# A change to a kernel

A Trainium2 kernel in Tile for eight cores. Each change is traced through the code before it is run; then its result is given, and at the end why.

## The inputs

From the reference program:

~~~python
D_MODEL = 1024
BATCH = 1
SEQ = 512
DEPTH = 1
CHUNK = 64
EPS = 1e-6
GMLP_BLOCK = 128
GMLP_GROUPS = 4
GMLP_GROUP_DIM = 128
GMLP_WIDTH = GMLP_GROUPS * GMLP_GROUP_DIM
HG_HEADS = 8
HG_DK = 128
HG_DV = D_MODEL // HG_HEADS
HG_WIDTH = HG_HEADS * HG_DK
HG_VWIDTH = HG_HEADS * HG_DV
N_BRANCH = 2
D_FF = 4 * D_MODEL
IN_SPLITS = (GMLP_WIDTH, GMLP_WIDTH, HG_WIDTH, HG_WIDTH, HG_VWIDTH, HG_VWIDTH, D_MODEL, D_MODEL)
IN_COLS = sum(IN_SPLITS)
DEPTH_2 = 2
N_A = DEPTH_2 // 2
N_B = DEPTH_2 - N_A
N_HEADS = 16
HEAD_DIM = D_MODEL // N_HEADS
CONV_W = 3
D_FF_2 = 2816
Q_BLOCK = 128
_drawn_inputs = setup_float32
def setup_float32(seed=0):
    out = dict(first_inputs(seed))
    for name, value in second_inputs(seed + 1).items():
        if name != "x":
            out[name + "_2"] = value
    return out
def setup_float32(seed=0):
    import zlib
    import numpy as np
    out = dict(_drawn_inputs(seed))
    spreads = {}
    factors = {'gmlp_ln_g': 3.265,
     'gmlp_ln_b': 8.0,
     'gmlp_bs': 2.757,
     'hg_norm_g': 2.942,
     'attn_norm_2': 3.383,
     'ffn_norm_2': 5.384,
     'kv_norm_2': 28.985,
     'k_norm_2': 31.997,
     'q_norm_2': 27.439}
    for name, (base, spread) in spreads.items():
        noise = np.random.default_rng([zlib.crc32(name.encode()), seed]).standard_normal(out[name].shape)
        drawn = base * np.exp(spread * noise) if base else spread * noise
        out[name] = __import__('jax').numpy.asarray(drawn.astype(out[name].dtype))
    for name, factor in factors.items():
        out[name] = (out[name] * factor).astype(out[name].dtype)
    return out
def setup_inputs():
    return {k: jnp.asarray(v).astype(jnp.bfloat16) for k, v in setup_float32(0).items()}
~~~

## The kernel

This version passes the check below. Parts that the changes do not touch are left out, as marked.

~~~python
import concourse.bass as bass
from concourse import mybir
F32 = mybir.dt.float32
F16 = mybir.dt.float16
BF = mybir.dt.bfloat16
ACT = mybir.ActivationFunctionType
OP = mybir.AluOpType
AX = mybir.AxisListType
RG = [list(range(8))]
ALL8 = ("core_a", "core_b", "hbm")
EPS = 1e-6
def input_shard_spec():
# ... lines 13 to 33 left out
SEGS = ((0, 256), (256, 256))
# ... lines 35 to 38 left out
def weave(lag, a, b):
    for _ in range(lag):
        next(a, None)
    live = [a, b]
    while live:
        for g in list(live):
            try:
                next(g)
            except StopIteration:
                live.remove(g)
class Seg:
    def __init__(self, i, t0, W, prev):
        self.i, self.t0, self.W, self.prev = i, t0, W, prev
        self.NT, self.NC = W // 128, W // 32
        self.tiles = range(t0 // 128, (t0 + W) // 128)
class Kern:
    def __init__(self, tc, ins, out, es):
        self.tc, self.nc, self.ins, self.out, self.es = tc, tc.nc, ins, out, es
        self.uid = 0
        op = lambda n, **k: es.enter_context(tc.tile_pool(name=n, bufs=1, **k))
        self.cp, self.wp, self.agp, self.rot = op("const"), op("weights"), op("ag"), op("rot")
        self.pp = op("ps", space=bass.MemoryType.PSUM)
    def id(self):
        self.uid += 1
        return self.uid
    def a(self, s, shape, dt, name):
        return self.ap_.tile(shape, dt, name="%s_%d" % (name, s.i))
    def r2(self, s, shape, dt, tag):
        return self.ap_.tile(shape, dt, name="%s_%d" % (tag, self.id()), tag=tag, bufs=len(SEGS))
    def xt(self, s):
        return self.rot.tile([128, s.W], F32, name="xres_%d" % self.id(), tag="xres", bufs=5)
    def r(self, shape, dt, tag="t"):
        n = 1
# ... lines 72 to 81 stand in the diff
        for j in range(n):
            self.mm(out, wfn(j), rfn(j), j == 0, j == n - 1)
    def act(self, out, in_, f, **kw):
        return self.nc.scalar.activation(out, in_, f, **kw)
    def tt(self, out, a, b, op, eng=None):
        return (eng or self.nc.vector).tensor_tensor(out, a, b, op)
    def stt(self, out, in0, s, in1, op0, op1):
        return self.nc.vector.scalar_tensor_tensor(out, in0, s, in1, op0, op1)
    def ts(self, out, in0, s1, op0, s2=None, op1=OP.bypass, eng=None):
        return (eng or self.nc.vector).tensor_scalar(out, in0, s1, s2, op0, op1)
    def agt(self, shape, dt, tag):
        pool = self.ap_ if tag in ("fin", "agm") else self.agp
        return pool.tile(shape, dt, name="%s_%d" % (tag, self.id()), tag=tag, bufs={"ag": 5, "fin": 4, "agm": 1}.get(tag, 2))
    def gather(self, s, srcs, stream):
        outs = [self.agt([src.shape[0], 8] + list(src.shape[1:]), dt, tag) for src, dt, tag in srcs]
        with self.tc.collective(replica_groups=RG, shared_outs=[o[:] for o in outs], sems=len(srcs), stream="%s%d" % (stream, s.i)) as cc:
            incs = [cc.remote_dma_broadcast_einops(o[:], src, remote_sem=sem, repeat="R p f -> S p R f")
                    for o, (src, _, _), sem in zip(outs, srcs, cc.sems)]
            for o, inc, sem in zip(outs, incs, cc.sems):
                cc.wait_inc(sem, inc, acquire=[o[:]])
        return outs
# ... lines 103 to 109 left out
    def later(self, src, shape, name, parts=None):
        t = self.wp.tile(shape, BF, name=name)
        for dst, sr in (parts(t) if parts else [(t[:], src)]):
            self.pending.append((t, dst, sr))
        return t
    def pump(self, n=1):
        for t, dst, src in self.pending[:n]:
            self.nc.vector.memset(dst[0:1, 0:1] if len(dst.shape) == 2 else dst[0:1, 0:1, 0:1], 0.0)
            self.nc.sync.dma_start(dst, src, allow_slow_non_contiguous=dst.shape[-1] < 16)
        del self.pending[:n]
    def table(self, name):
        self.nc.scalar.preload_act_table_set(name)
    def load(self, src, shape, name, pool=None):
        t = (pool or self.wp).tile(shape, BF, name=name)
        self.nc.sync.dma_start(t[:], src)
        return t
    def consts(self):
        nc, cp = self.nc, self.cp
        self.idf = cp.tile([128, 128], F32, name="idf")
        nc.gpsimd.memset(self.idf[:], 0.0)
        nc.gpsimd.affine_select(out=self.idf[:], in_=self.idf[:], compare_op=OP.not_equal, fill=1.0, base=0,
# ... lines 131 to 145 stand in the diff
        nc.vector.memset(self.onesb[:], 1.0)
        self.onerow = cp.tile([128, 256], F32, name="onerow")
        nc.vector.memset(self.onerow[:], 1.0)
    def consts2(self):
        nc, cp = self.nc, self.cp
        self.tri = cp.tile([128, 32], F32, name="tri")
        nc.gpsimd.memset(self.tri[:], 1.0)
        for r in range(4):
            s = slice(32 * r, 32 * r + 32)
            nc.gpsimd.affine_select(out=self.tri[s, :], in_=self.tri[s, :], compare_op=OP.is_ge, fill=0.0, base=0,
                                    pattern=[[1, 32]], channel_multiplier=-1)
        self.cmask = cp.tile([128, 128], BF, name="cmask")
# ... lines 158 to 160 left out
        self.blk = cp.tile([128, 128], BF, name="blk")
# ... lines 162 to 164 left out
        self.sel = cp.tile([2, 2, 128], F32, name="sel")
        nc.gpsimd.tensor_copy(self.sel[:], self.idf[0:2, 0:2].unsqueeze(2).to_broadcast([2, 2, 128]))
    def loads(self):
        nc, ins = self.nc, self.ins
        b1 = self.ap_
# ... lines 170 to 174 left out
        pid = self.pid = nc.sync.partition_id()
# ... lines 176 to 181 left out
        self.wzv = win(512, 64, "wzv")
        self.wzu = win(0, 64, "wzu")
# ... lines 184 to 186 left out
        p = self.ps((128, 8), BF)
        nc.tensor.transpose(p[:], gm8[:], self.idb[0:8, 0:8])
        self.g_mix = self.cp.tile([128, 8], F32, name="g_mix")
        nc.vector.tensor_copy(self.g_mix[:], p[:])
        vr = self.vr = self.cp.tile([64, 128], BF, name="vrow")
        nc.vector.memset(vr[:], 0.0)
        d = lambda r, n, src, c0=0, c1=128: nc.sync.dma_start(vr[r:r + n, c0:c1], src)
        d(0, 1, ins["hg_norm_g"][0:1, :])
        d(1, 1, ins["norm_ffn"][0:1, :])
        d(2, 1, ins["final_norm"][:].unsqueeze(0))
        d(3, 1, ins["attn_norm_2"][0:1, bass.ds(pid * 128, 128)])
        d(4, 2, ins["ffn_norm_2"][:, :])
        d(6, 3, ins["a_conv_2"][0])
# ... lines 200 to 214 stand in the diff
        self.xown = self.load(ins["x"][0, :, bass.ds(pid * 128, 128)].rearrange("(t p) c -> p t c", p=128), [128, 4, 128], "xown", b1)
        self.wupa = self.load(ins["w_up_a"][0].rearrange("(j p) n -> p j n", p=64), [64, 8, 128], "wupa")
        self.wupb = self.std("w_up_b", 1024, 128)
        self.wout = self.std("w_out", 1024, 128)
        self.wff1 = self.std("w_ff1", 1024, 512)
        self.pending = []
        w2 = ins["w_ff2"][0].rearrange("(j p) n -> p j n", p=128)
        self.wff2 = self.later(None, [128, 4, 1024], "wff2", lambda t: [(t[:, 0:2], w2[:, 0:2]), (t[:, 2:4], w2[:, 2:4])])
        ai = ins["a_w_in_2"]
        self.wain = [self.later(ai[0, :, bass.ds(pid * 128 + 1024 * i, 128)].rearrange("(j p) n -> p j n", p=128), [128, 8, 128], "wain%d" % i) for i in range(3)]
        self.waout = self.later(ins["a_w_out_2"][0].rearrange("(j p) n -> p j n", p=128), [128, 8, 128], "waout")
        self.wup, self.wdn = [], []
        self.ffw(0)
    def loads1(self):
        nc, b1, vr, ws = self.nc, self.ap_, self.vr, self.ws
        p = self.ps((128, 64), BF)
        nc.tensor.transpose(p[:], vr[:], self.idb[0:64, 0:64])
        vc = self.cp.tile([128, 64], F32, name="vcol")
        nc.vector.tensor_copy(vc[:], p[:])
        c = lambda i, n=128: vc[0:n, i:i + 1]
        self.g_hg, self.g_ffn, self.g_fin = c(0), c(1), c(2)
# ... lines 236 to 242 stand in the diff
        self.g_ffn_h = self.cp.tile([128, 1], F32, name="g_ffn_h")
        self.ts(self.g_ffn_h[:], c(1), 0.5, OP.mult)
        self.g_ffn_h = self.g_ffn_h[:]
        self.gfa = self.cp.tile([128, 1], F32, name="gfa")
        self.tt(self.gfa[:], c(2), c(3), OP.mult)
        wtp = self.ps((128, 128), BF)
        nc.tensor.transpose(wtp[:], ws[:], self.idb[:])
# ... lines 250 to 255 stand in the diff
        nc, pid = self.nc, self.pid
        fu, fd = self.ins["ffn_w_up_2"], self.ins["ffn_w_down_2"]
        self.wup.append([self.later(fu[l, :, bass.ds(pid * 352 + 2816 * i, 352)].rearrange("(j p) n -> p j n", p=128), [128, 8, 352], "wup%d%d" % (l, i)) for i in range(2)])
        self.wdn.append(self.later(None, [128, 3, 1024], "wdn%d" % l, lambda t: [
            (t[:, 0:2, :], fd[l, 0:256, :].rearrange("(j p) n -> p j n", p=128)), (t[0:96, 2, :], fd[l, 256:352, :])]))
    def loads2(self):
        nc, ins, pid = self.nc, self.ins, self.pid
        kv, qg = ins["w_kvf_2"], ins["b_w_qg_2"]
        ld = lambda src, n, c: self.later(src[:, bass.ds(pid * 128 + c, 128)].rearrange("(j p) n -> p j n", p=128), [128, 8, 128], n)
        raw = {"k": ld(kv, "wk", 0), "v": ld(kv, "wv", 1024), "q": ld(qg[0], "wq", 0), "g": ld(qg[0], "wg", 1024)}
# ... lines 266 to 291 stand in the diff
        n = len(srcs)
        p = self.ps((128, s.NT * n))
        for i, (src, sc) in enumerate(srcs):
            sq = self.r([128, s.W], BF, "sq")
            if sc is None:
                self.act(sq[:], src, ACT.Square)
            else:
                self.act(sq[:], src, ACT.Square, scale=sc)
            for t in range(s.NT):
                self.mm(p[:, s.NT * i + t:s.NT * i + t + 1], sq[:, 128 * t:128 * t + 128], self.onesb[:, 0:1], True, True)
        o = self.r([128, s.NT * n], F32, "st_own")
        self.nc.vector.tensor_copy(o[:], p[:])
        return o
    def scaled_x(self, s, g):
        xg = self.r([128, s.W], F32, "xg")
        self.act(xg[:], s.x[:], ACT.Copy, scale=g)
        return xg
    def send(self, s, p, half, g, xg, more=()):
        h = self.r([128, s.W], F16, "hsend")
        xn = self.xt(s)
        if g is None:
            self.tt(h[:], p, s.x[:], OP.add)
        else:
            self.stt(h[:], p, g, xg[:], OP.mult, OP.add)
        if half:
            self.stt(xn[:], p, 0.5, s.x[:], OP.mult, OP.add)
        else:
            self.tt(xn[:], p, s.x[:], OP.add)
        s.x = xn
        st = self.own_stats(s, [(xn[:], None)] + [(xn[:], m) for m in more])
        s.h, s.ss = self.gather(s, [(h[:], F16, "ag"), (st[:], F32, "stag")], "m")
    def sums(self, s):
        ss = self.r([128, s.ss.shape[2]], F32, "st_sum")
        self.nc.vector.tensor_reduce(ss[:], s.ss[:].rearrange("p r t -> p t r"), axis=AX.X, op=OP.add)
        return ss
    def rb(self, s):
        s.r4 = self.rstd(self.sums(s)[:], 1024, s.NT)
        return self.bcast(s, s.r4[:])
# ... lines 330 to 333 left out
    def b1_in(self, s):
        nc = self.nc
        ss = self.r([128, s.NT], F32, "ss1")
# ... lines 337 to 342 left out
        s.r1 = self.rstd(ss[:], 1024, s.NT)
    def b1_dh(self, s):
        r1 = s.r1
# ... lines 346 to 349 left out
    def b1_hT(self, s):
        dh = s.dh
        hT = s.hT = self.a(s, [128, 8, s.W], F16, "hT")
        for j in range(8):
# ... lines 354 to 359 left out
            else:
                self.ts(hT[:, j, :], p[:], self.g_mix[:, j:j + 1], OP.mult)
    def proj(self, s, w, m=128):
        o = self.ps((m, s.W))
        self.kmm(o[:], lambda j: w[:, j, :], lambda j: s.hT[:, j, :], 8)
        return o
    def tproj(self, s, w, n):
        o = self.ps((128, s.NT, n))
        for t in range(s.NT):
            for j in range(8):
                self.mm(o[:, t, :], s.hT[:, j, 128 * t:128 * t + 128], w[:, j, :], j == 0, j == 7)
        return o
    def b1_proj(self, s):
        nc, W, NT = self.nc, s.W, s.NT
        zf = self.proj(s, self.wzf)
        zfc = s.zfc = self.a(s, [128, W], F32, "zfc")
        self.ts(zfc[:], zf[:], -40.0, OP.max)
        zq = self.proj(s, self.wzq)
        zqc = s.zqc = self.a(s, [128, W], F32, "zqc")
        self.ts(zqc[:], zq[:], -40.0, OP.max)
        zi = self.tproj(s, self.wzi, 128)
# ... lines 381 to 390 stand in the diff
        self.act(s.tga[:], ga[:], ACT.Tanh, scale=0.5)
    def b1_gb(self, s):
        gb = self.proj(s, self.wgb)
        s.tgb = self.a(s, [128, s.W], F32, "tgb")
        self.act(s.tgb[:], gb[:], ACT.Tanh, scale=0.5)
    def b1_zo(self, s):
        zo = self.proj(s, self.wzo)
        s.zoc = self.a(s, [128, s.W], F32, "zoc")
        self.ts(s.zoc[:], zo[:], -40.0, OP.max)
    def b1_x(self, s):
        p = self.ps((128, s.W), BF)
        for k, t in enumerate(s.tiles):
            self.nc.tensor.transpose(p[:, 128 * k:128 * k + 128], self.xown[:, t, :], self.idb[:])
        s.x = self.xt(s)
        self.act(s.x[:], p[:], ACT.Copy)
    def softplus_neg(self, s, z, name):
        e = self.r([128, s.W], F32, "spe")
        self.act(e[:], z, ACT.Exp, scale=-1.0)
        L = self.a(s, [128, s.W], F32, name)
        self.act(L[:], e[:], ACT.Ln, bias=1.0)
        return L
    def hg_pre(self, s):
        nc, W, NC, zfc, zqc = self.nc, s.W, s.NC, s.zfc, s.zqc
# ... lines 414 to 429 left out
        qt = s.qt = self.a(s, [128, W], F32, "qt")
# ... lines 431 to 435 left out
        yield
        kt0 = self.r([128, W], F32, "kt0")
        self.act(kt0[:], kx[:], ACT.Exp, scale=-1.0)
        kt = s.kt = self.a(s, [128, W], F32, "kt")
        self.ts(kt[:], kt0[:], 1e18, OP.min)
        dm = self.r([128, NC], F32, "dm")
        if s.prev:
            self.tt(dm[:, 0:1], s.prev.C3[:, s.prev.NC - 1, 15:16], C3[:, 0, 15:16], OP.subtract)
        else:
            nc.vector.memset(dm[:, 0:1], 0.0)
        self.tt(dm[:, 1:NC], C3[:, 0:NC - 1, 15], C3[:, 1:NC, 15], OP.subtract)
        s.dd = self.a(s, [128, NC], F32, "dd")
        self.act(s.dd[:], dm[:], ACT.Exp)
        s.qh = self.a(s, [128, W], F32, "qh")
        self.tt(v3(s.qh), v3(qt), s.dd[:].unsqueeze(2).to_broadcast([128, NC, 32]), OP.mult)
    def hg_core(self, s):
        nc, W, NT, NC = self.nc, s.W, s.NT, s.NC
        kt, qt, v, dd = s.kt, s.qt, s.v, s.dd
        kTp = self.ps((128, W))
# ... lines 455 to 484 stand in the diff
        op_ = self.ps((128, W))
        for t in range(NT):
            self.mm(op_[:, 128 * t:128 * t + 128], v[:, t, :], Abd[:, t, :], True, False)
            for r in range(4):
                c = 4 * t + r
# ... lines 490 to 499 stand in the diff
        lo = self.r([128, W], F32, "lo")
        self.act(lo[:], oss[:], ACT.Ln, scale=1.0 / 128, bias=self.epsc[:])
        ea = self.r([128, W], F32, "ea")
# ... lines 503 to 510 stand in the diff
    def gmlp(self):
        nc, gv = self.nc, self.gv
        st = self.r([128, 2, 4], F32, "lnst")
        nc.vector.tensor_reduce(st[:, 0, :], gv[:], axis=AX.X, op=OP.add)
        gsq = self.r([128, 4, 64], F32, "gsq")
        self.tt(gsq[:], gv[:], gv[:], OP.mult)
        nc.vector.tensor_reduce(st[:, 1, :], gsq[:], axis=AX.X, op=OP.add)
        (self.stg,) = self.gather(self.all, [(st[:].rearrange("p a b -> p (a b)"), F32, "stag")], "g")
    def gmlp2(self):
        nc, NT, gv = self.nc, 4, self.gv
        ln = self.r([128, 2 * NT], F32, "lnsum")
        nc.vector.tensor_reduce(ln[:], self.stg[:].rearrange("p r s -> p s r"), axis=AX.X, op=OP.add)
        mu = self.r([128, NT], F32, "mu")
        self.ts(mu[:], ln[:, 0:NT], 1.0 / 512, OP.mult)
        m2 = self.r([128, NT], F32, "m2")
        self.tt(m2[:], mu[:], mu[:], OP.mult)
        var = self.r([128, NT], F32, "var")
        self.stt(var[:], ln[:, NT:2 * NT], 1.0 / 512, m2[:], OP.mult, OP.subtract)
# ... lines 529 to 547 stand in the diff
    def b1_up(self, s):
        W = s.W
        ya = self.ps((128, W))
        self.kmm(ya[:], lambda j: self.wupa[:, j, :], lambda j: self.gmag[:, j, s.t0:s.t0 + W], 8)
        ma = self.r([128, W], F32, "ma")
        self.stt(ma[:], s.tga[:], 1.0, ya[:], OP.add, OP.mult)
        yb = self.ps((128, W))
        self.kmm(yb[:], lambda j: self.wupb[:, j, :], lambda j: s.oag[:, j, :], 8)
        mb2 = self.r([128, W], F32, "mb2")
        self.stt(mb2[:], s.tgb[:], 1.0, yb[:], OP.add, OP.mult)
        mix = self.r([128, W], F16, "mix")
        self.tt(mix[:], ma[:], mb2[:], OP.add)
        (s.mag,) = self.gather(s, [(mix[:], F16, "ag")], "m")
    def b1_out(self, s):
        s.xg = self.scaled_x(s, self.g_ffn)
        xo = self.ps((128, s.W))
        self.kmm(xo[:], lambda j: self.wout[:, j, :], lambda j: s.mag[:, j, :], 8)
        self.send(s, xo[:], True, self.g_ffn_h, s.xg)
# ... lines 566 to 570 left out
    def ff(self, s):
        W, h = s.W, s.h
        a = self.a(s, [128, 4, W], F16, "ffact")
        ps = []
        for m in range(4):
            if m == 3:
                rb = self.rb(s)
# ... lines 578 to 586 left out
    def ff2(self, s):
        W, a = s.W, s.ffa
        parts = self.r2(s, [128, 8, W], F16, "parts")
        for d in range(8):
            p = self.ps((128, W))
            self.kmm(p[:], lambda j: self.wff2[:, j, 128 * d:128 * d + 128], lambda j: a[:, j, :], 4)
            self.evac(d, parts[:, d, :], p[:])
        s.o = self.a2a(s, parts[:], s.W, F16, "ag")
    def ff_rs(self, s):
        p = self.rs(s)
        self.send(s, p[:], False, self.gfa[:], self.scaled_x(s, self.gfa[:]), more=[self.g_fin])
    def l0_in(self, s):
        nc, W, NT, h = self.nc, s.W, s.NT, s.h
        p = {}
        for i in (1, 2, 0):
            p[i] = self.ps((128, W))
            self.kmm(p[i][:], lambda j: self.wain[i][:, j, :], lambda j: h[:, j, :], 8)
            if i == 2:
                cs = self.r([128, W], F32, "cs")
                self.act(cs[:], p[1][:], ACT.Copy)
# ... lines 607 to 622 stand in the diff
        bs = self.r([128, W], F32, "bs_")
        self.tt(bs[:], p[0][:], rr[:], OP.mult)
        cvo = self.r([128, W], F32, "cvo")
        self.conv(s, ch, self.cv_a, cvo[:], 128)
# ... lines 627 to 636 stand in the diff
        else:
            self.nc.vector.memset(dst, 0.0)
    def conv(self, s, src, taps, out, n):
        W = s.W
        t0 = self.r([128, W], F32, "cv0")
        self.act(t0[0:n, :], src[0:n, 2:2 + W], ACT.Copy, scale=taps[2][0:n, :])
        t1 = self.r([128, W], F32, "cv1")
# ... lines 644 to 650 stand in the diff
    def ffn(self, s, l):
        nc, W, h = self.nc, s.W, s.h
        g = self.a(s, [128, 3, W], F16, "ffg%d" % l)
        wa, wg = self.wup[l]
        am = self.r2(s, [128, 3, 2 + W], F32, "am")
        for m, n in ((slice(0, 2), 128), (2, 96)):
            self.halo(s, am[0:n, m, 0:2], s.prev and s.prev.am[0:n, m, s.prev.W:s.prev.W + 2])
        s.am = am
        N = (128, 128, 96)
        def up(w, m):
            p = self.ps((N[m], W))
# ... lines 662 to 686 stand in the diff
        parts = self.r2(s, [128, 8, W], F16, "parts")
        dn = self.wdn[l]
        for d in range(8):
            p = self.ps((128, W))
            for m in range(3):
                n = 128 if m < 2 else 96
                self.mm(p[:], dn[0:n, m, 128 * d:128 * d + 128], g[0:n, m, :], m == 0, m == 2)
            self.evac(d, parts[:, d, :], p[:])
# ... lines 695 to 701 stand in the diff
        self.kn = A([128, 512], F16, name="kn")
        self.vs = A([128, 4, 128], F16, name="vs")
    def l1_proj(self, s):
# ... lines 705 to 723 stand in the diff
        fz = self.r([2, W], F32, "fz")
        self.tt(fz[:], pf[:], rb[0:2, :], OP.mult)
        fz2 = self.r([2, W], F32, "fz2")
        self.ts(fz2[:], fz[:], self.bf_c, OP.add, -40.0, OP.max)
        fe = self.r([2, W], F32, "fe")
        self.act(fe[:], fz2[:], ACT.Exp, scale=-1.0)
        fl = self.r([2, W], F32, "fl")
        self.act(fl[:], fe[:], ACT.Ln, bias=1.0)
        z = self.r([128, 2, W], F32, "zkq")
        self.tt(z[:], pkq[:], rb[:].unsqueeze(1).to_broadcast([128, 2, W]), OP.mult)
        sq = self.r([128, 2, W], BF, "sq")
        self.act(sq[:], z[:], ACT.Square)
        p = self.ps((128, 2 * W))
        self.mm(p[:], self.blk[:], sq[:].rearrange("p a b -> p (a b)"), True, True)
        yield
        c = s.c = self.a(s, [2, W], F32, "cc")
        init = s.prev.c[:, s.prev.W - 1:s.prev.W] if s.prev else 0.0
        nc.vector.tensor_tensor_scan(c[:], self.onerow[0:2, 0:W], fl[:], init, OP.mult, OP.add)
# ... lines 742 to 765 left out
    def l1_score(self, s):
        nc = self.nc
        s.P = []
        for k, i in enumerate(s.tiles):
            for hd in range(2):
                hs = slice(64 * hd, 64 * hd + 64)
# ... lines 772 to 778 left out
                nm = self.r([128, 1], F32, "sN")
# ... lines 780 to 784 left out
    def l1_att(self, s):
# ... lines 786 to 801 left out
        for k, i in enumerate(s.tiles):
            q = slice(128 * k, 128 * k + 128)
            ot = self.ps((128, 128))
            for hd in range(2):
                hs = slice(64 * hd, 64 * hd + 64)
# ... lines 807 to 810 left out
    def l1_out(self, s):
        xg = self.scaled_x(s, self.g_f[1])
# ... lines 813 to 815 left out
    def down_last(self, s):
        nc, g, dn, NT = self.nc, s.g, self.wdn[1], s.NT
# ... lines 818 to 831 left out
    def finish(self, s):
# ... lines 833 to 839 left out
    def build(self):
        segs = []
        for i, (t0, W) in enumerate(SEGS):
            segs.append(Seg(i, t0, W, segs[-1] if segs else None))
        def each(*fs):
            for f in fs:
                for s in segs:
                    f(s)
        with self.tc.manual_schedule():
            self.table("natural_log_exp_and_others")
            self.consts()
            with self.tc.tile_pool(name="b1", bufs=1, reuse_waits="tile") as self.ap_:
                self.loads()
                each(self.b1_in)
                each(self.b1_dh, self.b1_hT)
                self.consts2()
                self.gv = self.ap_.tile([128, 4, 64], F32, name="gv")
                self.u = self.ap_.tile([64, 512], F32, name="u")
                A, B = segs
# ... lines 859 to 912 stand in the diff
~~~

## The check

Each version is built for the chip and then run in the instruction-level simulator with its race detector on. The run must end, and the outputs must be finite and agree with the reference within bounds. A version can fail by a data race, a semaphore race, a deadlock, NaN or inf, wrong values, a read of memory that it has not written, or a refusal by the build. The simulator fills memory that was never written with NaN and refuses most reads of bytes that still belong to an earlier tile. Tile gives a tile its slot at its first write; tiles of one tag take their slots in the order in which the code first writes them, while other ready work may be reordered; a deadlock over slots is found when the kernel is built.

## Change 1, to the kernel above

~~~diff
--- before.py
+++ after.py
@@ -72,10 +72,13 @@
         for d in shape[1:]:
             n *= d
         by = n * mybir.dt.size(dt)
-        cls, bufs = ("w2k", 8) if by > 1024 else ("w1k", 16) if by > 512 else ("w5h", 8) if by > 64 else ("tiny", 24)
+        cls, bufs = ("w2k", 8) if by > 1024 else ("w1k", 24) if by > 512 else ("w5h", 8) if by > 64 else ("tiny", 24)
         return self.rot.tile(shape, dt, name="%s_%d" % (tag, self.id()), tag=cls, bufs=bufs)
     def ps(self, shape, dt=F32):
-        return self.pp.tile(list(shape), dt, name="ps_%d" % self.id(), tag="ps", bufs=8)
+        return self.pp.tile(list(shape), dt, name="ps_%d" % self.id(), tag="ps", bufs=7)
+    def warm(self, n):
+        for _ in range(n):
+            self.mm(self.wps[:], self.idb[:], self.wrow[:], True, True)
     def mm(self, out, lhsT, rhs, start, stop):
         return self.nc.tensor.matmul(out, lhsT, rhs, start=start, stop=stop)
     def kmm(self, out, wfn, rfn, n):
@@ -131,15 +134,15 @@
                                 pattern=[[-1, 128]], channel_multiplier=1)
         self.nhalf = cp.tile([128, 8], F32, name="nhalf")
         nc.gpsimd.memset(self.nhalf[:], -0.5)
-        self.nexp = cp.tile([128, 8], F32, name="nexp")
-        nc.gpsimd.memset(self.nexp[:], -0.5)
-        nc.gpsimd.memset(self.nexp[:, 2 * (SEGS[0][1] // 128):8], -1.0)
         self.epsc = cp.tile([128, 1], F32, name="epsc")
         nc.vector.memset(self.epsc[:], EPS)
         self.idb = cp.tile([128, 128], BF, name="idb")
         nc.vector.tensor_copy(self.idb[:], self.idf[:])
         self.idh = cp.tile([128, 128], F16, name="idh")
         nc.vector.tensor_copy(self.idh[:], self.idf[:])
+        self.wrow = cp.tile([128, 512], BF, name="wrow")
+        nc.gpsimd.memset(self.wrow[:], 1.0)
+        self.wps = self.pp.tile([128, 512], F32, name="wps", tag="warm", bufs=1)
         self.onesf = cp.tile([128, 128], F32, name="onesf")
         nc.vector.memset(self.onesf[:], 1.0)
         self.onesb = cp.tile([128, 128], BF, name="onesb")
@@ -200,15 +203,14 @@
         for m in range(3):
             n = 128 if m < 2 else 96
             d(9 + 6 * m, 6, ins["ffn_conv_2"][:, :, 128 * m:128 * m + n].rearrange("l i c -> (l i) c"), 0, n)
-        d(27, 8, ins["kv_norm_2"][:].rearrange("(j p) -> j p", p=128))
-        d(35, 8, ins["attn_norm_2"][1, :].rearrange("(j p) -> j p", p=128))
+        d(27, 1, ins["kv_norm_2"][bass.ds(pid * 128, 128)].unsqueeze(0))
+        d(28, 1, ins["attn_norm_2"][1:2, bass.ds(pid * 128, 128)])
         d(43, 1, ins["b_f_2"][:].unsqueeze(0), 0, 2)
+        d(46, 1, ins["gmlp_ln_g"][0:1, :], 0, 64)
+        d(47, 1, ins["gmlp_ln_b"][0:1, :], 0, 64)
         for h in range(2):
             d(44, 1, ins["k_norm_2"][:].unsqueeze(0), 64 * h, 64 * h + 64)
             d(45, 1, ins["q_norm_2"][0:1, :], 64 * h, 64 * h + 64)
-        self.lnraw = b1.tile([128, 2, 64], BF, name="lnraw")
-        nc.sync.dma_start(self.lnraw[:, 0, :], ins["gmlp_ln_g"][0:1, :].to_broadcast([128, 64]))
-        nc.sync.dma_start(self.lnraw[:, 1, :], ins["gmlp_ln_b"][0:1, :].to_broadcast([128, 64]))
         self.bsrow = b1.tile([64, 128], BF, name="bsrow")
         nc.sync.dma_start(self.bsrow[:], ins["gmlp_bs"][0, 0:1, :].to_broadcast([64, 128]))
         ws = self.ws = self.load(ins["gmlp_ws"][0, 0], [128, 128], "ws", b1)
@@ -236,7 +238,7 @@
         self.g_f = [c(4), c(5)]
         self.cv_a = [c(6 + i) for i in range(3)]
         self.cv_f = [[[c(9 + 6 * m + 3 * l + i) for i in range(3)] for m in range(3)] for l in range(2)]
-        self.g_kv, self.g_q1 = vc[:, 27:35], vc[:, 35:43]
+        self.g_kvo, self.g_q1o = c(27), c(28)
         self.bf_c, self.kn_c = c(43, 2), c(44)
         self.qn_c = self.cp.tile([128, 1], F32, name="qn_c")
         self.ts(self.qn_c[:], c(45), 0.125, OP.mult)
@@ -250,6 +252,11 @@
         self.wsT = b1.tile([128, 128], BF, name="wsT")
         nc.vector.tensor_copy(self.wsT[:], wtp[:])
         nc.vector.memset(self.wsT[64:128, 0:64], 0.0)
+        rsp = self.ps((64, 128))
+        self.mm(rsp[:], self.onesb[:, 0:64], self.wsT[:], True, True)
+        self.ln_g = c(46, 64)
+        self.lnD = b1.tile([64, 128], F32, name="lnD")
+        self.stt(self.lnD[:], rsp[:], c(47, 64), self.bsrow[:], OP.mult, OP.add)
     def std(self, n, K, cols, pool=None):
         return self.load(self.ins[n][0].rearrange("(j p) n -> p j n", p=128), [128, K // 128, cols], "w_" + n, pool)
     def ffw(self, l):
@@ -266,26 +273,22 @@
         raw["f"] = self.later(kv[:, bass.ds(pid * 2 + 2048, 2)].rearrange("(j p) n -> p j n", p=128), [128, 8, 2], "wf")
         self.wbout = self.later(ins["b_w_out_2"][0].rearrange("(j p) n -> p j n", p=128), [128, 8, 128], "wbout")
         self.ffw(1)
-        self.raw = raw
-    def fold(self, names):
-        for nm in names:
-            w, g = self.raw[nm], self.g_q1 if nm in "qg" else self.g_kv
-            n = w.shape[2]
-            o = self.wp.tile([128, 8, n], F16, name="fold_" + nm)
-            self.tt(o[:], w[:], g.unsqueeze(2).to_broadcast([128, 8, n]), OP.mult)
-            self.fw[nm] = o
+        self.fw = raw
     def rstd(self, ss, n, w):
         t = self.r([128, w], F32, "rs_t")
         self.ts(t[:], ss, 1.0 / n, OP.mult, EPS, OP.add)
         r = self.r([128, w], F32, "rs_r")
         self.nc.gpsimd.tensor_tensor(r[:], t[:], self.nhalf[:, 0:w], OP.pow)
         return r
-    def bcast(self, s, r4, dest=None):
+    def bcast_ps(self, s, r4):
         dg = self.r([128, s.NT, 128], F32, "diag")
         self.tt(dg[:], self.idf[:].unsqueeze(1).to_broadcast([128, s.NT, 128]), r4.unsqueeze(2).to_broadcast([128, s.NT, 128]), OP.mult)
         p = self.ps((128, s.W))
         self.mm(p[:], self.onesf[:], dg[:].rearrange("p a b -> p (a b)"), True, True)
-        o = dest or self.r([128, s.W], F32, "rbc")
+        return p
+    def bcast(self, s, r4):
+        p = self.bcast_ps(s, r4)
+        o = self.r([128, s.W], F32, "rbc")
         self.act(o[:], p[:], ACT.Copy)
         return o
     def own_stats(self, s, srcs):
@@ -381,10 +384,16 @@
         v = s.v = self.a(s, [128, NT, 128], F32, "v")
         self.act(v[:], zi[:], ACT.Copy)
     def b1_zvu(self, s):
-        zv = self.tproj(s, self.wzv, 64)
-        self.act(self.gv[:, s.t0 // 128:s.t0 // 128 + s.NT, :], zv[:], ACT.Gelu)
-        zu = self.proj(s, self.wzu, 64)
-        self.act(self.u[:, s.t0:s.t0 + s.W], zu[:], ACT.Gelu)
+        W, NT = s.W, s.NT
+        z = self.ps((128, 512))
+        s.zv, s.zu = z[:, 0:64 * NT].rearrange("p (t c) -> p t c", t=NT), z[0:64, 64 * NT:64 * NT + W]
+        for t in range(NT):
+            for j in range(8):
+                self.mm(s.zv[:, t, :], s.hT[:, j, 128 * t:128 * t + 128], self.wzv[:, j, :], j == 0, j == 7)
+        self.kmm(s.zu, lambda j: self.wzu[:, j, :], lambda j: s.hT[:, j, :], 8)
+    def b1_gelu(self, s):
+        self.act(self.gv[:, s.t0 // 128:s.t0 // 128 + s.NT, :], s.zv, ACT.Gelu)
+        self.act(self.u[:, s.t0:s.t0 + s.W], s.zu, ACT.Gelu)
     def b1_ga(self, s):
         ga = self.proj(s, self.wga)
         s.tga = self.a(s, [128, s.W], F32, "tga")
@@ -455,30 +464,33 @@
         for t in range(NT):
             nc.tensor.transpose(kTp[:, 128 * t:128 * t + 128], kt[:, 128 * t:128 * t + 128], self.idf[:])
         kT = self.a(s, [128, W], F32, "kT")
-        self.act(kT[:], kTp[:], ACT.Copy)
-        T = s.T = self.a(s, [128, NC, 128], F32, "T")
-        last = (lambda c: s.prev.T[:, s.prev.NC - 1, :] if c == 0 else T[:, c - 1, :])
+        nc.vector.tensor_copy(kT[:], kTp[:])
         kvp = [self.ps((128, NT, 128)) for _ in range(4)]
         for t in range(NT):
             for r in range(4):
                 q = slice(32 * r, 32 * r + 32)
                 self.mm(kvp[r][:, t, :], kT[q, 128 * t:128 * t + 128], v[q, t, :], True, True)
+        A = self.ps((128, NT, 32))
+        for c in range(NC):
+            t, r = c // 4, c % 4
+            self.mm(A[32 * r:32 * r + 32, t, :], kt[:, 32 * c:32 * c + 32], qt[:, 32 * c:32 * c + 32], True, True)
+        Abd = self.a(s, [128, NT, 128], F32, "Abd")
+        nc.gpsimd.memset(Abd[:], 0.0)
+        s.kvp, s.Asc, s.Abd = kvp, A, Abd
+    def hg_state(self, s):
+        nc, NT, NC, dd, kvp, A, Abd = self.nc, s.NT, s.NC, s.dd, s.kvp, s.Asc, s.Abd
+        T = s.T = self.a(s, [128, NC, 128], F32, "T")
+        last = (lambda c: s.prev.T[:, s.prev.NC - 1, :] if c == 0 else T[:, c - 1, :])
         for c in range(NC):
             t, r = c // 4, c % 4
             if c == 0 and not s.prev:
                 nc.vector.tensor_copy(T[:, 0, :], kvp[0][:, 0, :])
             else:
                 self.stt(T[:, c, :], last(c), dd[:, c:c + 1], kvp[r][:, t, :], OP.mult, OP.add)
-        A = self.ps((128, NT, 32))
-        for c in range(NC):
-            t, r = c // 4, c % 4
-            self.mm(A[32 * r:32 * r + 32, t, :], kt[:, 32 * c:32 * c + 32], qt[:, 32 * c:32 * c + 32], True, True)
-        Abd = self.a(s, [128, NT, 128], F32, "Abd")
-        nc.gpsimd.memset(Abd[:], 0.0)
         for r in range(4):
             q = slice(32 * r, 32 * r + 32)
             self.tt(Abd[q, :, q], A[q, :, :], self.tri[q, :].unsqueeze(1).to_broadcast([32, NT, 32]), OP.mult)
-        s.Abd, s.last = Abd, last
+        s.last = last
     def hg_out(self, s):
         nc, W, NT, NC = self.nc, s.W, s.NT, s.NC
         v, Abd, last = s.v, s.Abd, s.last
@@ -490,10 +502,10 @@
                 if c or s.prev:
                     self.mm(op_[:, 32 * c:32 * c + 32], last(c), s.qh[:, 32 * c:32 * c + 32], False, r == 3)
         yield
-        osb = self.a(s, [128, W], F32, "osb")
-        nc.vector.tensor_copy(osb[:], op_[:])
         osq = self.r([128, W], BF, "sq")
         self.act(osq[:], op_[:], ACT.Square)
+        og = self.r([128, W], F32, "ogx")
+        self.stt(og[:], op_[:], self.g_hg, s.zoc[:], OP.mult, OP.mult)
         yield
         oss = self.ps((128, W))
         self.mm(oss[:], self.onesb[:], osq[:], True, True)
@@ -503,8 +515,6 @@
         self.stt(ea[:], lo[:], 0.5, s.Lo[:], OP.mult, OP.add)
         eb = self.r([128, W], F32, "eb")
         self.act(eb[:], ea[:], ACT.Exp, scale=-1.0)
-        og = self.r([128, W], F32, "ogx")
-        self.stt(og[:], osb[:], self.g_hg, s.zoc[:], OP.mult, OP.mult)
         of = self.r([128, W], F16, "of")
         self.tt(of[:], og[:], eb[:], OP.mult)
         (s.oag,) = self.gather(s, [(of[:], F16, "ag")], "m")
@@ -529,19 +539,17 @@
         self.mu, self.rl = mu, self.rstd(var[:], 1.0, NT)
     def gmlp3(self):
         nc, NT, gv, mu, rl = self.nc, 4, self.gv, self.mu, self.rl
-        n1 = self.r([128, NT, 64], F32, "n1")
+        nmr = self.r([128, NT], F32, "nmr")
+        self.stt(nmr[:], mu[:], -1.0, rl[:], OP.mult, OP.mult)
+        n1 = self.r([128, NT, 64], F16, "n1")
         for t in range(NT):
-            self.ts(n1[:, t, :], gv[:, t, :], mu[:, t:t + 1], OP.subtract, rl[:, t:t + 1], OP.mult)
-        n2 = self.r([128, NT, 64], F32, "n2")
-        self.tt(n2[:], n1[:], self.lng[:, 0:1, :].to_broadcast([128, NT, 64]), OP.mult)
-        vn = self.r([128, NT, 64], F16, "vn")
-        self.tt(vn[:], n2[:], self.lng[:, 1:2, :].to_broadcast([128, NT, 64]), OP.add)
+            self.act(n1[:, t, :], gv[:, t, :], ACT.Identity, scale=rl[:, t:t + 1], bias=nmr[:, t:t + 1])
         mx = self.ps((64, 512))
         for t in range(NT):
-            self.mm(mx[:, 128 * t:128 * t + 128], vn[:, t, :], self.wsT[:], True, True)
+            self.mm(mx[:, 128 * t:128 * t + 128], n1[:, t, :], self.wsT[:], True, True)
         mb = self.r([64, 512], F32, "mb")
-        self.tt(mb[:].rearrange("p (t q) -> p t q", t=NT), mx[:].rearrange("p (t q) -> p t q", t=NT),
-                self.bsrow[:].unsqueeze(1).to_broadcast([64, NT, 128]), OP.add)
+        self.stt(mb[:].rearrange("p (t q) -> p t q", t=NT), mx[:].rearrange("p (t q) -> p t q", t=NT), self.ln_g,
+                 self.lnD[:].unsqueeze(1).to_broadcast([64, NT, 128]), OP.mult, OP.add)
         gm = self.r([64, 512], F16, "gm")
         self.tt(gm[:], mb[:], self.u[:], OP.mult)
         (self.gmag,) = self.gather(self.all, [(gm[:], F16, "agm")], "g")
@@ -607,16 +615,20 @@
                 ch0 = self.r([128, W], F32, "ch0")
                 self.tt(ch0[:], p[2][:], cs[:], OP.mult)
                 ss = self.sums(s)
-                t = self.r([128, 3 * NT], F32, "l0t")
-                self.ts(t[:, 0:NT], ss[:, 0:NT], 1.0 / 1024, OP.mult, EPS, OP.add)
+                t = s.l0t = self.r([128, NT], F32, "l0t")
+                self.ts(t[:], ss[:, 0:NT], 1.0 / 1024, OP.mult, EPS, OP.add)
                 t2 = self.r([128, NT], F32, "l0t2")
                 self.ts(t2[:], ss[:, NT:2 * NT], 1.0 / 1024, OP.mult)
-                for k in (1, 2):
-                    self.stt(t[:, k * NT:(k + 1) * NT], t[:, 0:NT], EPS, t2[:], OP.mult, OP.add)
-                r12 = self.r([128, 3 * NT], F32, "l0r")
-                nc.gpsimd.tensor_tensor(r12[:], t[:], self.nexp[:, 0:3 * NT], OP.pow)
-        rr = self.bcast(s, r12[:, NT:2 * NT])
-        rr2 = self.bcast(s, r12[:, 2 * NT:3 * NT])
+                t3 = self.r([128, NT], F32, "l0t3")
+                self.stt(t3[:], t[:], EPS, t2[:], OP.mult, OP.add)
+                r2 = self.r([128, NT], F32, "l0r")
+                nc.gpsimd.tensor_tensor(r2[:], t3[:], self.nhalf[:, 0:NT], OP.pow)
+        rrp = self.bcast_ps(s, r2[:])
+        yield
+        rr2 = self.r([128, W], F32, "rr2")
+        self.act(rr2[:], rrp[:], ACT.Square)
+        rr = self.r([128, W], F32, "rr")
+        self.act(rr[:], rrp[:], ACT.Copy)
         ch = s.ch = self.a(s, [128, 2 + W], F32, "ch")
         self.halo(s, ch[:, 0:2], s.prev and s.prev.ch[:, s.prev.W:s.prev.W + 2])
         self.tt(ch[:, 2:2 + W], ch0[:], rr2[:], OP.mult)
@@ -627,10 +639,6 @@
         u = self.r([128, W], F16, "uu")
         self.tt(u[:], cvo[:], bs[:], OP.mult)
         (s.uag,) = self.gather(s, [(u[:], F16, "ag")], "m")
-        r1b = self.bcast(s, r12[:, 0:NT])
-        x2 = self.xt(s)
-        self.stt(x2[:], s.x[:], self.g_fin, r1b[:], OP.mult, OP.mult)
-        s.x = x2
     def halo(self, s, dst, src):
         if s.prev:
             self.nc.vector.tensor_copy(dst, src)
@@ -644,7 +652,14 @@
         self.stt(t1[0:n, :], src[0:n, 1:1 + W], taps[1][0:n, :], t0[0:n, :], OP.mult, OP.add)
         self.stt(out, src[0:n, 0:W], taps[0][0:n, :], t1[0:n, :], OP.mult, OP.add)
     def l0_out(self, s):
+        r1 = self.r([128, s.NT], F32, "l0r1")
+        self.nc.gpsimd.tensor_tensor(r1[:], s.l0t[:], self.nhalf[:, 0:s.NT], OP.pow)
+        r1b = self.bcast_ps(s, r1[:])
+        x2 = self.xt(s)
+        self.stt(x2[:], r1b[:], self.g_fin, s.x[:], OP.mult, OP.mult)
+        s.x = x2
         xg = self.scaled_x(s, self.g_f[0])
+        yield
         xo = self.ps((128, s.W))
         self.kmm(xo[:], lambda j: self.waout[:, j, :], lambda j: s.uag[:, j, :], 8)
         self.send(s, xo[:], False, self.g_f[0], xg)
@@ -662,25 +677,25 @@
             self.kmm(p[:], lambda j: w[:, j, 128 * m:128 * m + N[m]], lambda j: h[:, j, :], 8)
             return p
         pa = [up(wa, m) for m in range(3)]
+        yield
         rb = self.rb(s)
+        yield
         for m, n in enumerate(N):
             self.tt(am[0:n, m, 2:2 + W], pa[m][:], rb[0:n, :], OP.mult)
-        sr = []
+        taps = self.cv_f[l]
+        cv = [self.r([128, W], F32, "cv%d" % k) for k in range(6)]
         for m, n in enumerate(N):
-            cv = self.r([128, W], F32, "cvout")
-            self.conv(s, am[:, m, :], self.cv_f[l][m], cv[0:n, :], n)
-            si = self.r([128, W], F32, "si")
-            self.act(si[0:n, :], cv[0:n, :], ACT.Silu)
-            sr.append(si)
-        s.up = up, sr, rb, g, N, wg
-    def ffn2(self, s):
-        up, sr, rb, g, N, wg = s.up
-        W = s.W
+            self.act(cv[m][0:n, :], am[0:n, m, 2:2 + W], ACT.Copy, scale=taps[m][2][0:n, :])
+        for m, n in enumerate(N):
+            self.stt(cv[3 + m][0:n, :], am[0:n, m, 1:1 + W], taps[m][1][0:n, :], cv[m][0:n, :], OP.mult, OP.add)
+            self.stt(cv[m][0:n, :], am[0:n, m, 0:W], taps[m][0][0:n, :], cv[3 + m][0:n, :], OP.mult, OP.add)
+            self.act(cv[3 + m][0:n, :], cv[m][0:n, :], ACT.Silu)
+        yield
         pg = [up(wg, m) for m in range(3)]
+        yield
         for m, n in enumerate(N):
-            z = self.r([128, W], F32, "sr")
-            self.tt(z[0:n, :], sr[m][0:n, :], rb[0:n, :], OP.mult)
-            self.tt(g[0:n, m, :], pg[m][:], z[0:n, :], OP.mult)
+            self.tt(cv[m][0:n, :], cv[3 + m][0:n, :], rb[0:n, :], OP.mult)
+            self.tt(g[0:n, m, :], pg[m][:], cv[m][0:n, :], OP.mult)
         s.g = g
     def down(self, s, l):
         W, g = s.W, s.g
@@ -695,7 +710,14 @@
         s.o = self.a2a(s, parts[:], s.W, F16, "ag")
     def ffn_rs(self, s):
         p = self.rs(s)
-        self.send(s, p[:], False, None, None)
+        hs = [self.r([128, s.W], F16, "hsend") for _ in range(2)]
+        xn = self.xt(s)
+        self.stt(hs[0][:], p[:], self.g_kvo, s.xg[0][:], OP.mult, OP.add)
+        self.tt(xn[:], p[:], s.x[:], OP.add)
+        self.stt(hs[1][:], p[:], self.g_q1o, s.xg[1][:], OP.mult, OP.add)
+        s.x = xn
+        st = self.own_stats(s, [(xn[:], None)])
+        s.h, s.ss, s.hq = self.gather(s, [(hs[0][:], F16, "ag"), (st[:], F32, "stag"), (hs[1][:], F16, "ag")], "m")
     def l1_tiles(self):
         A = self.ap_.tile
         self.nb = [A([128, 512], F32, name="nb%d" % h) for h in range(2)]
@@ -705,19 +727,19 @@
         nc, W, NT, h = self.nc, s.W, s.NT, s.h
         sl = slice(s.t0, s.t0 + W)
         def proj(nm, o):
-            self.kmm(o, lambda j: self.fw[nm][:, j, :], lambda j: h[:, j, :], 8)
+            self.kmm(o, lambda j: self.fw[nm][:, j, :], lambda j: (s.hq if nm in "qg" else h)[:, j, :], 8)
         pf = self.ps((2, W))
         proj("f", pf[:])
         pkq = self.ps((128, 2, W))
         proj("k", pkq[:, 0, :])
-        proj("q", pkq[:, 1, :])
-        yield
-        rb = self.rb(s)
-        r4 = s.r4
         vp = self.ps((128, NT, 128))
         for t in range(NT):
             for j in range(8):
                 self.mm(vp[:, t, :], h[:, j, 128 * t:128 * t + 128], self.fw["v"][:, j, :], j == 0, j == 7)
+        yield
+        rb = self.rb(s)
+        r4 = s.r4
+        proj("q", pkq[:, 1, :])
         pg = self.ps((128, W))
         proj("g", pg[:])
         yield
@@ -859,54 +881,75 @@
                 self.all = Seg(9, 0, 512, None)
                 each(self.b1_proj, self.b1_zo)
                 weave(1, self.hg_pre(A), self.hg_pre(B))
+                self.pump(2)
+                each(self.b1_zvu)
+                self.hg_core(A)
+                self.pump(2)
                 for s in segs:
                     s.Lo = self.softplus_neg(s, s.zoc[:], "Lo")
                 self.table("gelu_and_others")
-                each(self.b1_zvu)
+                each(self.b1_gelu)
+                self.hg_state(A)
                 self.gmlp()
+                self.hg_core(B)
+                each(self.b1_ga)
+                hA, hB = self.hg_out(A), self.hg_out(B)
+                next(hA)
+                self.pump(2)
+                self.hg_state(B)
                 self.loads1()
-                self.lng = self.ap_.tile([128, 2, 64], F32, name="lng")
-                self.nc.vector.tensor_copy(self.lng[:], self.lnraw[:])
-                self.hg_core(A)
-                self.pump(2)
-                each(self.b1_ga)
                 self.gmlp2()
-                self.hg_core(B)
-                self.pump(2)
+                self.pump(3)
                 each(self.b1_gb)
+                next(hB)
                 self.table("natural_log_exp_and_others")
+                next(hA)
                 self.gmlp3()
-                weave(1, self.hg_out(A), self.hg_out(B))
-                self.pump(3)
+                next(hB)
+                weave(0, hA, hB)
+                self.pump(1)
                 each(self.b1_x)
                 for f in (self.b1_up, self.b1_out):
                     for s in segs:
                         f(s)
                         self.pump(1)
+                    self.warm(3)
             self.wp = self.es.enter_context(self.tc.tile_pool(name="w2", bufs=1, reuse_waits="tile"))
             self.ap_ = self.es.enter_context(self.tc.tile_pool(name="b2", bufs=1, reuse_waits="tile"))
             self.loads2()
             self.l1_tiles()
-            self.fw = {}
-            for f in (self.ff, self.ff2, self.ff_rs, self.l0_in):
-                each(f)
-                self.pump(3 if f == self.ff else 1)
+            self.pump(5)
+            each(self.ff, self.ff2)
+            self.warm(2)
+            each(self.ff_rs)
+            self.warm(4)
+            weave(1, self.l0_in(A), self.l0_in(B))
+            self.pump(1)
             self.table("silu_and_others")
-            self.l0_out(A)
-            self.fold("k")
-            self.l0_out(B)
-            self.fold("v")
-            self.pump(1)
-            each(lambda s: self.ffn(s, 0), self.ffn2)
-            self.fold("q")
-            self.pump(1)
+            weave(1, self.l0_out(A), self.l0_out(B))
+            self.warm(4)
+            self.ffn_pair(A, B, 0)
+            for s in segs:
+                s.xg = [self.scaled_x(s, g) for g in (self.g_kvo, self.g_q1o)]
             each(lambda s: self.down(s, 0))
             self.table("natural_log_exp_and_others")
-            self.pump(1)
-            self.fold("gf")
+            self.warm(2)
+            each(self.ffn_rs)
+            self.warm(4)
             self.pump(9)
-            each(self.ffn_rs)
             weave(2, self.l1_proj(A), self.l1_proj(B))
             each(self.l1_score, self.l1_att)
             self.table("silu_and_others")
-            each(self.l1_out, lambda s: self.ffn(s, 1), self.ffn2, self.down_last, self.finish)
+            self.warm(2)
+            each(self.l1_out)
+            self.warm(4)
+            self.ffn_pair(A, B, 1)
+            each(self.down_last)
+            self.warm(2)
+            each(self.finish)
+    def ffn_pair(self, A, B, l):
+        a, b = self.ffn(A, l), self.ffn(B, l)
+        for k, g in enumerate((a, a, b, a, a, b, b, b, a, b)):
+            next(g, None)
+            if k == 2:
+                self.pump(2)
~~~

### Trace

1. Hunks in order.
- `r`/`ps`: w1k rises from 16 to 24 slots, `ps` falls from 8 to 7 banks, and `warm` is added on one bank (tag "warm").
- `consts`: `nexp` goes; `wrow` and `wps` come.
- `loads`: rows 27 to 42, 46 and 47 of `vr` change; `lnraw` goes.
- `loads1`: `g_kvo`, `g_q1o`, `ln_g`, `lnD`.
- `loads2`/`fold`: raw weights are used unfolded. `bcast` is split into `bcast_ps`.
- `b1_zvu`/`b1_gelu`: one bank for zv and zu, read later.
- `hg_core`/`hg_state`/`hg_out`: split, `osb` removed.
- `gmlp3`: affine moved behind the matmul.
- `l0_in`/`l0_out`: `r1` moved, yields added.
- `ffn`: a five-stage generator; `ffn2` merged into it.
- `ffn_rs`: three-way gather with `s.hq`. `l1_proj` reads `s.hq`.
- `build`: new order, `ffn_pair`.

2. Banks. `ps` with 7 plus `wps` with 1 makes 8 banks, which is what the Trainium skill's PSUM page gives per partition. In the `b1` phase `each(self.b1_zvu)` holds 2 banks. `hg_core(A)` adds kTp, four kvp and A. kTp is read by `nc.vector.tensor_copy(kT[:], kTp[:])` before A's first matmul, so at most 7 are live. `b1_gelu` frees two and `hg_state(A)` frees five. `hg_core(B)` leaves 5, the `b1_ga` tiles pass through, and `next(hA)` makes 6. `hg_state(B)` then releases five. No slot cycle here.

3. The shared bank in `b1_zvu`. zv takes columns 0:128 and zu takes 128:384 of 512. Every group finishes on the PE before the next `start` in that bank. The clear touches written-bits, not data, and nothing accumulates onto a finished group. This closes.

4. `gmlp3` algebra. Before: (n1·g + b) against wsT, plus bs. Now: `mx·ln_g + lnD`, with `lnD = rsp·b + bsrow` and rsp the column sums from `self.onesb[:, 0:64]`. `wsT[64:128, 0:64]` is zeroed before rsp is formed. `c(46, 64)` is row 46 after the transpose, filled by `d(46, ...)`. The Identity form gives gv·rl − mu·rl. Equal, and each scalar operand is [128,1] or [64,1].

5. `loads1` before its readers. `g_hg` is first read in the second stage of `hg_out`, at `next(hA)` after the second table switch; `loads1()` stands earlier. `lnD` is read in `gmlp3`, later still. This closes.

6. Pending loads. `loads` queues 2 + 3 + 1 + 4 = 10. The pumps 2+2+2+3+1 issue all ten before `loads2`. That queues 6 + 4 = 10: `pump(5)` issues k, v, q, g and f, `pump(1)` issues wbout, `pump(2)` in the first `ffn_pair` issues both wup1, and `pump(9)` issues wdn1. Every weight is issued before its matmul.

7. `l0_in`, `l0_out`. With one yield each, `weave(1, a, b)` runs A1, A2, B1, B2. For `l0_in`, B's halo `s.prev.ch[:, s.prev.W:s.prev.W + 2]` is in part 2 and A's `ch[:, 2:2 + W]` write is in A2. The write comes first. The Square of rrp equals t3^-1, which was the old second power. `s.l0t` sits in tiny (24 slots), with about ten tiny tiles between its write and its read. This closes.

8. `ffn_pair`. The stages of `ffn` are: S0, the halo and pa; S1, `rb`; S2, the am writes and the convolution; S3, pg; S4, the product. The order `(a, a, b, a, a, b, b, b, a, b)` gives A0, A1, B0, A2, A3, B1, B2, B3, A4, B4. Bank counts: 3, 4 (back to 3), 6, 3, 6, 7 (back to 6), 3, 6, 3, 0. Seven suffices. For w1k: dg, rbc and six cv per segment make 16 of 24. No deadlock.

9. Does B's halo still find A's data? The unchanged head of `ffn` is in S0: `self.halo(s, am[0:n, m, 0:2], s.prev and s.prev.am[0:n, m, s.prev.W:s.prev.W + 2])`, then `s.am = am`. For B, `s.prev` is A, so `halo` issues `self.nc.vector.tensor_copy(dst, src)` on A's columns 256:258. Those columns are written by `self.tt(am[0:n, m, 2:2 + W], pa[m][:], rb[0:n, :], OP.mult)`, which covers 2:258 and stands after A's second yield, in A2.

10. B0 is trip k = 2 and A2 is trip k = 3. At B0 the name `s.prev.am` exists, since A0 set it, but A's tile has had only `self.nc.vector.memset(dst, 0.0)` on columns 0:2. The tile's slot was taken at that memset, so the copy has a valid address and unwritten bytes.

11. Can ordering rescue it? Tile derives dependencies from accesses as they are traced. The copy is traced first, so A2's write becomes a write after a read and waits for the copy. The copy cannot be held for a write traced later. Both are also VectorE instructions under `manual_schedule`, with the copy ahead. Before the change, `each(lambda s: self.ffn(s, 0), self.ffn2)` ran all of A's `ffn` first, so the fault is new.

12. What the copy meets. `am` lies in pool "b2", opened after "b1" closed. The columns hold either bytes of an earlier tile, whose read is refused, or the NaN fill. Both are a read of memory this tile has not written. Unrefused, the NaN would reach B's first two columns through `am[0:n, m, 0:W]` and `am[0:n, m, 1:1 + W]`, then Silu.

13. Remaining places. `ffn_rs` gathers ag, stag, ag and unpacks `s.h, s.ss, s.hq` in that order. Counted in traced order, o_B, hA and hqA, then four gathered tiles, are live in the 5 "ag" slots. In `l1_proj`, q starts in the half of pkq that k does not use, after k is complete; with vp early, about 6 or 7 banks are live, with some consumers left out. The second `ffn_pair` repeats the halo fault.

14. Weighing. Slot counts, algebra and load order hold. The halo read in `ffn_pair(A, B, 0)` precedes its producer on every schedule, and nothing found earlier fails. The forecast is a read of never-written or stale tile bytes, with NaN as the less likely label.

Verdict before the run: it reads memory that it has not written, or goes out of bounds (chance of passing: 3 in 100).

### Result

The version read memory that it had not written, or went out of bounds.

~~~text
concourse.bass_interp.WorkerFailure: Worker process crashed during simulation: 1 (exit code 1), 2 (exit code 1), 3 (exit code 1), 4 (exit code 1), 5 (exit code 1), 7 (exit code 1), 8 (exit code 1)
Worker 1 raised RuntimeError: Attempt to read data for sbuf tensor am_280_1546 (id: 285) accessed memory that's potentially conflicting with
- kt_0_498 (line 65, id: 92)
- qh_0_505 (line 65, id: 95)
~~~

## Trying a fix

Steps 9 to 12 found this fault. The tensor `am_280_1546` is an `am` tile in pool "b2"; `kt_0_498` and `qh_0_505` are segment 0's "b1" tiles, whose bytes its unwritten columns still hold. B's halo must be traced after A2, in both pairs.

~~~diff
--- before.py
+++ after.py
@@ -669,6 +669,4 @@
         wa, wg = self.wup[l]
         am = self.r2(s, [128, 3, 2 + W], F32, "am")
-        for m, n in ((slice(0, 2), 128), (2, 96)):
-            self.halo(s, am[0:n, m, 0:2], s.prev and s.prev.am[0:n, m, s.prev.W:s.prev.W + 2])
         s.am = am
         N = (128, 128, 96)
@@ -683,4 +681,6 @@
         for m, n in enumerate(N):
             self.tt(am[0:n, m, 2:2 + W], pa[m][:], rb[0:n, :], OP.mult)
+        for m, n in ((slice(0, 2), 128), (2, 96)):
+            self.halo(s, am[0:n, m, 0:2], s.prev and s.prev.am[0:n, m, s.prev.W:s.prev.W + 2])
         taps = self.cv_f[l]
         cv = [self.r([128, W], F32, "cv%d" % k) for k in range(6)]
~~~

The halo moves to the third stage, and B2 follows A2 in `ffn_pair`, so columns 256:258 are written when B copies them, in both layers. The convolution still reads after the halo. Both `am` tiles are first written in the order A, B, and no tile or bank is added. What remains is a fault after the first `ffn_pair`, hidden so far, such as in the three-way gather or in `l1_proj`. Chance of passing: 85 in 100.

The patched version passed the check.

The run confirms that the patched version passes the whole check, both `ffn_pair` calls included; the patched version was not run on a chip. The patch cures the fault: B's halo copy now follows A's write. It gives up only the early place of the halo; stage order, `warm` and slot counts stay. Tracing A2 before B0 in the tuple of `ffn_pair` would also put the read after the write (not run), but would change the stage order; A2 holds no matmul, so the order on TensorE would stay.

## Why change 1 failed

The deciding rule is that Tile takes dependencies from the accesses in traced order, so a read traced before its producer cannot wait for it. The check's text adds that most reads of bytes that still belong to an earlier tile are refused.

Before the change, `each(lambda s: self.ffn(s, 0), self.ffn2)` protected the same halo lines, because it finished A's `ffn` before B's began.

A chip would be harmed (not run): the Trainium skill's PSUM page calls VectorE's queue strict FIFO, so B's first two columns would convolve stale bytes.

The trace in hindsight. Step 10 decided it and holds: B0 at k = 2 stands before A2 at k = 3. The recounts agree: banks 3, 4, 6, 3, 6, 7, 3, 6, 3, 0 and 16 of 24 w1k slots in step 8, ten loads in each batch in step 6. The result settles step 12's choice between refusal and NaN: the read was refused. The `l1_proj` bank count in step 13 rests partly on left-out consumers, as it says. The second `ffn_pair` it names shares the same `ffn`, so the patched version has that halo cured too.

To carry over. When sequential per-segment functions become interleaved generators, list the stages in their traced order and check that each read of the previous segment's tile falls after the stage that writes those columns.
